# A change to a kernel

A Trainium2 kernel in raw Bass. Each change is traced through the code before it is run; then its result is given, and at the end why.

## The inputs

From the reference program:

~~~python
D_MODEL = 1024
BATCH = 1
SEQ = 512
DEPTH = 1
CHUNK = 64
Q_BLOCK = 128
TOKEN_BLOCK = 128
EPS = 1e-6
SB_HEADS = 8
SB_HEAD_DIM = 64
SB_WIDTH = SB_HEADS * SB_HEAD_DIM
MLA_HEADS = 8
MLA_NOPE_DIM = 64
MLA_ROPE_DIM = 32
MLA_QK_DIM = MLA_NOPE_DIM + MLA_ROPE_DIM
MLA_V_DIM = 64
MLA_Q_RANK = 384
MLA_KV_RANK = 256
MLA_WIDTH = MLA_HEADS * MLA_V_DIM
ROPE_THETA = 10000.0
MIX_WIDTH = SB_WIDTH + MLA_WIDTH
IN_SPLITS = (SB_WIDTH, 2 * SB_WIDTH, 3 * SB_WIDTH,
             3 * SB_WIDTH + MLA_Q_RANK,
             3 * SB_WIDTH + MLA_Q_RANK + MLA_KV_RANK)
IN_PROJ_WIDTH = 3 * SB_WIDTH + MLA_Q_RANK + MLA_KV_RANK + MLA_ROPE_DIM
PEER_HEADS = 8
PEER_N_KEYS = 128
PEER_N_EXPERTS = PEER_N_KEYS * PEER_N_KEYS
PEER_KEY_DIM = 256
PEER_HALF_DIM = PEER_KEY_DIM // 2
PEER_TOPK = 16
HEAD_DIM = 64
N_HEADS = D_MODEL // HEAD_DIM
ML_HEADS = N_HEADS // 4
FOX_HEADS = (N_HEADS - ML_HEADS) // 2
MOBA_HEADS = N_HEADS - ML_HEADS - FOX_HEADS
FOX_W = FOX_HEADS * HEAD_DIM
def setup_inputs(seed=0):
    out = dict(first_inputs(seed))
    for name, value in second_inputs(seed + 1).items():
        if name != "x":
            out[name + "_2"] = value
    return out
def setup_inputs(seed=0):
    import zlib
    import numpy as np
    out = dict(_drawn_inputs(seed))
    spreads = {}
    factors = {'attn_norm': 2.718,
     'cq_norm': 5.819,
     'ckv_norm': 3.772,
     'q_norm': 5.11,
     'k_norm': 5.144,
     'sb_out_norm': 5.322,
     'mla_out_norm': 5.332,
     'ffn_norm': 8.0,
     'peer_w_q': 5.248,
     'peer_sub_keys': 5.24,
     'peer_u': 5.77,
     'peer_v': 5.215,
     'b_ada_2': 7.261,
     'norm1_g_2': 8.0,
     'norm2_g_2': 22.819,
     'fox_f_bias_2': 25.389,
     'fox_q_g_2': 23.049,
     'fox_k_g_2': 25.532,
     'ml_conv_b_2': 64.0,
     'ml_i_bias_2': 64.0,
     'ml_f_bias_2': 43.493,
     'ml_h_g_2': 64.0,
     'moba_q_g_2': 24.601,
     'moba_k_g_2': 22.799,
     'ml_conv_w_2': 6.075}
    for name, (base, spread) in spreads.items():
        noise = np.random.default_rng([zlib.crc32(name.encode()), seed]).standard_normal(out[name].shape)
        drawn = base * np.exp(spread * noise) if base else spread * noise
        out[name] = __import__('jax').numpy.asarray(drawn.astype(out[name].dtype))
    for name, factor in factors.items():
        out[name] = (out[name] * factor).astype(out[name].dtype)
    return out
~~~

## The kernel

This version passes the check below. Parts that the changes do not touch are left out, as marked.

~~~python
from contextlib import ExitStack
import math
import numpy as np
import concourse.bass as bass
import concourse.mybir as mybir
F32 = mybir.dt.float32
F32R = mybir.dt.float32r
BF16 = mybir.dt.bfloat16
I32 = mybir.dt.int32
U32 = mybir.dt.uint32
ALU = mybir.AluOpType
ACT = mybir.ActivationFunctionType
# ... lines 13 to 15 left out
T = 512
TB = T // P
# ... lines 18 to 21 left out
SB_H, HD = 8, 64
# ... lines 23 to 29 left out
ML_H, FOX_H, MOBA_H = 4, 6, 6
SM_H = FOX_H + MOBA_H
# ... lines 32 to 43 left out
def program(nc, a, out):
    with ExitStack() as ctx:
# ... lines 46 to 50 left out
        def sem(name):
            return ctx.enter_context(nc.semaphore(name))
# ... lines 53 to 58 left out
        hT, hT_r = sb_twin("hT", [P, KD, T])
# ... lines 60 to 64 left out
        ones = sb("ones", [P, T])
# ... lines 66 to 71 left out
        GQ, GK = 2, 2 + SM_H
        gains = sb("gains", [P, GK + SM_H])
# ... lines 74 to 81 left out
        def view(start, *dims, of=None):
            n = math.prod(dims)
            assert start + n <= ARENA, (start, dims)
            ap = arena[:, start:start + n] if of is None else of[:, :]
            if len(dims) == 2:
                ap = ap.rearrange("p (a b) -> p a b", b=dims[1])
            if len(dims) == 3:
                ap = ap.rearrange("p (a b c) -> p a b c", b=dims[1], c=dims[2])
            return ap
# ... lines 91 to 125 left out
        def norm_T(tag, src, segments, dst, dstT, gain_cols=None, shift_cols=None, gain_row=None,
# ... lines 127 to 133 left out
            with nc.Block() as block:
# ... lines 135 to 143 left out
                def _(act):
# ... lines 145 to 157 left out
                    for k in range(kt):
                        act.wait_ge(turned, k + 1)
                        o, i = dstT[:, k, :], psum[k % 4][:, 0:nt * P]
                        if shift_cols is not None:
                            ins = nc.scalar.activation(o, i, ACT.Identity, scale=gain_cols(k), bias=shift_cols(k))
# ... lines 163 to 213 left out
        def attention(tag, kind, heads, K, scratch, stage, q_gain, k_gain, v, dst, mask, kbias=None,
# ... lines 215 to 217 left out
            qT, kT = view(s0 + 768, 512), view(s0 + 1280, 512)
# ... lines 219 to 236 left out
            with nc.Block() as block:
# ... lines 238 to 242 left out
                def _(pool):
                    nc.gpsimd.memset(qT[K:, :], 0.0)
                    pool.drain()
                    nc.gpsimd.memset(kT[K:, :], 0.0)
# ... lines 247 to 257 left out
                def _(pe):
# ... lines 259 to 270 left out
                    def score(h, tb):
                        n = width(tb)
                        pe.wait_ge(probs_ready, TB * h + tb + 1)
                        nc.tensor.matmul(s_ps[tb % AHEAD][:, 0:n], qT[:, tb * P:(tb + 1) * P], kT[:, 0:n],
# ... lines 275 to 346 left out
                def _(act):
# ... lines 348 to 364 left out
                    def block_of(h, tb):
                        n, b = width(tb), tb % AHEAD
                        s = s_ps[b][:, 0:n]
                        if kind == "softmax":
                            act.wait_ge(ready_for_exp, TB * h + tb + 1)
                            act.wait_ge(turned, TB * h + tb + 1)
                            nc.scalar.activation(probs[:, b, 0:n], s, ACT.Exp, bias=peak[:, tb:tb + 1],
                                                 accum_out=total[:, tb:tb + 1]).then_inc(probs_ready, 1)
                        elif kind == "mlstm":
                            act.wait_ge(scores, TB * h + tb + 1)
                            act.wait_ge(probs_ready, TB * h + tb + 1)
                            nc.scalar.activation(work[:, b, 0:n], decay_ps[b][:, 0:n], ACT.Exp,
                                                 bias=decay[1](tb, h)).then_inc(half, 1)
                        else:
# ... lines 379 to 384 left out
                            nc.scalar.activation(work[:, b, 0:n], work[:, b, 0:n], ACT.Ln,
                                                 bias=1.0).then_inc(half, 1)
# ... lines 387 to 425 left out
                def _(dve):
# ... lines 427 to 433 left out
                    def prepare(h):
                        if stage:
                            dve.wait_ge(k_turned, h + 1)
                            dve.wait_ge(scores, TB * h)
                            if k_gain is None:
                                nc.vector.tensor_copy(kT[0:K, :], k_ps[0:K, :]).then_inc(k_ready, 1)
                            elif kbias:
                                nc.vector.tensor_scalar(kT[0:K, :], k_ps[0:K, :], k_gain(h), None, ALU.mult)
                                nc.vector.tensor_copy(kT[K:K + 1, :], kbias(h)).then_inc(k_ready, 1)
                            else:
                                nc.vector.tensor_scalar(kT[0:K, :], k_ps[0:K, :], k_gain(h), None,
                                                        ALU.mult).then_inc(k_ready, 1)
                        else:
                            dve.wait_ge(scores, TB * h)
                            nc.vector.tensor_copy(kT[0:K, :], qk_T(h)[1]).then_inc(k_ready, 1)
# ... lines 449 to 530 left out
        GT = 2 * P
        U_RING, V_RING, DIAG, Q_T, SC = 0, R * D, 2 * R * D, 2 * R * D + R * P, 2 * R * D + R * P + 2 * GT
        W_Q = SC + 2 * PH * 2 * PN
# ... lines 534 to 574 left out
        with nc.Block() as block:
# ... lines 576 to 625 left out
            def _(pe):
# ... lines 627 to 629 left out
                for i in range(2):
                    nc.tensor.transpose(psum[0][0:SM_H, P + 8 + i:P + 9 + i], bias_row[0:1, i, 0:SM_H], ident[0:1, 0:1])
# ... lines 632 to 635 left out
            def _(dve):
# ... lines 637 to 664 left out
                nc.vector.tensor_copy(bias_cols[0:SM_H, :], psum[0][0:SM_H, P + 8:P + 10])
# ... lines 666 to 919 left out
        (pads_zeroed, q_turned, k_turned, q_ready, k_ready, scored, logged, ready_for_exp, probs_ready, turned, turned_out,
         summed, stored) = attention_sems
        counts_from_zero(attention_sems)
        UNITS = 4 * SB_H
        class Att:
            pass
        def att_places(group, gap, offsets, sb_kT, mla_kT, sb_qT, mla_qT, s_ps, t_ps, o_ps, k_ps, q_ps, scratch, shared):
# ... lines 927 to 929 left out
            p.kT, p.qT = (sb_kT, mla_kT), (sb_qT, mla_qT)
# ... lines 931 to 938 left out
        def due(p, slot, stage):
            at = slot - p.offsets[stage]
            u = at // p.gap
            return u + p.group * UNITS if at % p.gap == 0 and 0 <= u < UNITS else None
        def head_due(p, slot, lead):
            at = slot + lead
            n = at // (2 * p.gap)
            return n + p.group * UNITS // 2 if at % (2 * p.gap) == 0 and 0 <= n < UNITS // 2 else None
        def head_bufs(p, head):
            kind, h = head // SB_H % 2, head % SB_H
            n = len(p.kT[kind])
            return kind, h, n, p.qT[kind][head % n], p.kT[kind][head % n]
# ... lines 951 to 971 left out
        def copy_q(p, act, head):
# ... lines 973 to 976 left out
            after(act, scored, 2 * (head - n) + 2)
            nc.scalar.activation(qT[0:K, :], p.q_ps[0:K, 0:GT], ACT.Copy,
                                 scale=gains[0:K, 0:1] if kind else float(HD) ** -0.5).then_inc(q_ready, 1)
        def copy_k(p, dve, head):
            kind, h, n, _, kT = head_bufs(p, head)
# ... lines 982 to 984 left out
            after(dve, scored, 2 * (head - n) + 2)
            if kind:
                nc.vector.tensor_scalar(kT[0:K, :], p.k_ps[0:K, 0:p.n_max], gains[0:K, 1:2], None,
                                        ALU.mult).then_inc(k_ready, 1)
            else:
                nc.vector.tensor_copy(kT[0:K, :], p.k_ps[0:K, 0:p.n_max]).then_inc(k_ready, 1)
        def score(p, pe, u):
            kind, h, tb, n = unit_of(p, u)
            _, _, _, qT, kT = head_bufs(p, u // 2)
# ... lines 994 to 998 left out
            nc.tensor.matmul(s[:, 0:n], qT[:, u % 2 * P:(u % 2 + 1) * P], kT[:, 0:n], start=True, stop=False)
            nc.tensor.matmul(s[:, tb * P:n], ident_bf[:, :], (chunk_mask if kind else strict_mask)[:, :], start=False,
                             stop=True).then_inc(scored, 1)
        def log_one_plus(p, act, u):
# ... lines 1003 to 1006 left out
            act.wait_ge(scored, u + 1)
# ... lines 1008 to 1012 left out
            nc.scalar.activation(o, o, ACT.Ln, bias=1.0).then_inc(logged, 1)
        def before_exp(p, dve, u):
            kind, h, tb, n = unit_of(p, u)
            s = p.s_ps[u % len(p.s_ps)][:, 0:n]
            if kind:
                dve.wait_ge(scored, u + 1)
# ... lines 1019 to 1021 left out
            dve.wait_ge(logged, u // UNITS * (UNITS // 2) + u % UNITS + 1)
# ... lines 1023 to 1030 left out
        def exponents(p, act, u):
# ... lines 1032 to 1034 left out
            if kind:
                after(act, stored, u - 1)
                nc.scalar.activation(p.probs[:, 0:n], p.s_ps[u % len(p.s_ps)][:, 0:n], ACT.Exp, bias=peak[:, u % 2:u % 2 + 1],
# ... lines 1038 to 1040 left out
        def turn_probs(p, pe, u):
# ... lines 1042 to 1044 left out
            if p.shared and (u + 1) // 2 + 1 <= UNITS:
# ... lines 1046 to 1054 left out
        def sum_values(p, pe, u):
# ... lines 1056 to 1058 left out
            if p.shared and u // 2 + 2 <= UNITS:
# ... lines 1060 to 1086 left out
        A_SLOTS = range(-3, 2 * UNITS + 8)
# ... lines 1088 to 1238 left out
        BE = B0 + att_b.gap * UNITS + 4
# ... lines 1240 to 1284 left out
        conv_k = view(PROJ_SB + 5632, 2, T)
        log_f, m_i = view(PROJ_SB + 6656, T), view(PROJ_SB + 7168, T)
        conv_q_of = [view(Y2 + 3072, 2, GT), view(17920, 2, GT)]
        SMALL2 = Y2 + 3584
        ss_2, ml_cols = view(SMALL2, 2, 2 * SM_H), view(SMALL2 + 48, 2, 2, ML_H)
# ... lines 1290 to 1294 left out
        class Gates:
            def __init__(self, at, n):
                self.pre, self.t = view(at, GT), view(at + GT, GT)
                self.cum, self.bias, self.top, self.floor = (view(at + 2 * GT + i * n, n) for i in range(4))
        gate_of = [Gates(W_Q, GT), Gates(18432, T)]
# ... lines 1300 to 1332 left out
        g2_pre, g2_log, g2_done, g2_floor = sem("g2_pre"), sem("g2_log"), sem("g2_done"), sem("g2_floor")
        g2_turned, cols_ready = sem("g2_turned"), sem("cols_ready")
        conv_loaded, conv_summed, conv_ready = sem("conv_loaded"), sem("conv_summed"), sem("conv_ready")
# ... lines 1336 to 1339 left out
        row_moved, ones_ready = sem("row_moved"), sem("ones_ready")
# ... lines 1341 to 1358 left out
        def load_w_out_a(sync, i):
            if i < 2:
                sync.wait_ge(in2_summed, 9 + i)
            else:
                sync.wait_ge(stored, 3 * UNITS)
# ... lines 1364 to 1370 left out
        def rms_square(act, g, i):
            act.drain()
            after(act, r2_summed, 2 * g + i)
            nc.scalar.activation(squares_of[g].rearrange("p n d -> p (n d)"), proj2_of[g][:, i, 0:SM_QK],
                                 ACT.Square).then_inc(r2_squared, 1)
        def rms_reduce(dve, g, i):
            dve.wait_ge(r2_squared, 2 * g + i + 1)
            ins = nc.vector.tensor_reduce(ss_2[:, i, :], squares_of[g], AX, ALU.add)
            if i == 1:
                dve.drain()
                both = ss_2.rearrange("p b n -> p (b n)")
                ins = nc.vector.tensor_scalar(both, both, 1.0 / HD, EPS, ALU.mult, ALU.add)
            ins.then_inc(r2_summed, 1)
# ... lines 1384 to 1389 left out
        def rms_scale(dve, g, i):
            dve.wait_ge(r2_ready, g + 1)
            heads = proj2_of[g][:, i, 0:SM_QK].rearrange("p (n d) -> p n d", d=HD)
            nc.vector.tensor_tensor(heads, heads, ss_2[:, i, :].unsqueeze(2).to_broadcast([P, 2 * SM_H, HD]),
                                    ALU.mult).then_inc(r2_scaled, 1)
        def gates_add(dve, g, ps):
            nc.vector.tensor_scalar(gate_of[g].pre[0:NG, :], ps[0:NG, 0:GT], gate_bias[0:NG, 0:1], None, ALU.add)
            nc.vector.tensor_scalar(m_i[MF:MF + ML_H, g * GT:(g + 1) * GT], ps[MF:MF + ML_H, GT:2 * GT],
                                    gate_bias[MF:MF + ML_H, 1:2], None, ALU.add).then_inc(g2_pre, 1)
        def gates_log(act, g):
            pre, t = gate_of[g].pre, gate_of[g].t
# ... lines 1401 to 1405 left out
            nc.scalar.activation(t[0:NG, :], t[0:NG, :], ACT.Ln, bias=1.0).then_inc(g2_log, 1)
        def gates_sum(dve, g):
            w, n, r = gate_of[g], (g + 1) * GT, slice(MF, MF + ML_H)
            dve.wait_ge(places_ready, g + 1)
            nc.vector.tensor_scalar(w.bias[0:SM_H, 0:n], w.bias[0:SM_H, 0:n], bias_cols[0:SM_H, 1:2], None, ALU.mult)
# ... lines 1411 to 1416 left out
            nc.vector.scalar_tensor_tensor(out=w.bias[0:SM_H, 0:n], in0=w.cum[0:SM_H, 0:n], scalar=bias_cols[0:SM_H, 0:1],
                                           in1=w.bias[0:SM_H, 0:n], op0=ALU.mult, op1=ALU.add)
            nc.vector.tensor_tensor(w.bias[r, 0:n], m_i[r, 0:n], w.cum[r, 0:n], ALU.subtract)
            dve.drain()
            nc.vector.tensor_tensor_scan(w.top[r, 0:n], w.bias[r, 0:n], w.bias[r, 0:n], 0.0, ALU.max, ALU.max)
# ... lines 1422 to 1424 left out
            nc.vector.tensor_scalar(w.top[r, 0:n], w.top[r, 0:n], -1.0, None, ALU.mult).then_inc(g2_done, 1)
        def gates_floor(act, g):
            o = gate_of[g].floor[MF:MF + ML_H, g * GT:(g + 1) * GT]
            act.wait_ge(g2_done, g + 1)
            nc.scalar.activation(o, o, ACT.Exp, scale=-1.0).then_inc(g2_floor, 1)
        def gates_turn(pe, g, ps):
            r = slice(MF, MF + ML_H)
            pe.wait_ge(g2_floor, g + 1)
            for i, rows_of in enumerate((gate_of[g].top, gate_of[g].floor)):
# ... lines 1434 to 1452 left out
        def silu(act, g):
# ... lines 1454 to 1457 left out
            ins.then_inc(conv_ready, 1)
# ... lines 1459 to 1464 left out
        def gate_square(act, g):
            act.wait_ge(stored, (3 + g) * UNITS)
# ... lines 1467 to 1490 left out
        def o2_turn(pe, g, k):
            if k == 0:
                pe.wait_ge(stored, (3 + g) * UNITS)
# ... lines 1494 to 1506 left out
            if k == KD - 1:
                ins.then_inc(o2_summed, 1)
        def o2_add(dve, g, b, banks):
            tb = 2 * g + b
            dve.wait_ge(o2_summed, tb + 1)
            dve.wait_ge(g_copied, 1)
            for half in range(2):
                c = slice(half * 512, (half + 1) * 512)
                nc.vector.tensor_tensor(rows[:, tb, c], banks[half][:, :], gate_row[:, c], ALU.mult)
            dve.drain()
            nc.vector.tensor_tensor(x[:, tb, :], x[:, tb, :], rows[:, tb, :], ALU.add).then_inc(o2_added, 1)
        class Att2:
            pass
        def att2_places(g, gap, offsets, q_lead, s_ps, decay_ps, t_ps, o_ps, k_ps, q_ps, qT, kT, probs, probsT, work0, rows_in_k,
                        o_beside_s):
            p = Att2()
            p.o_beside_s = o_beside_s
            p.g, p.gap, p.offsets, p.q_lead, p.n_max = g, gap, offsets, q_lead, GT * (g + 1)
            p.s_ps, p.decay_ps, p.t_ps, p.o_ps, p.k_ps, p.q_ps = s_ps, decay_ps, t_ps, o_ps, k_ps, q_ps
            p.qT, p.kT, p.probs, p.probsT, p.work0, p.rows_in_k = qT, kT, probs, probsT, work0, rows_in_k
            p.U0, p.E0, p.H0, p.L0 = (2 + g) * UNITS, 2 * UNITS + 2 * SM_H * g, UNITS + SM_H * g, UNITS + 2 * ML_H * g
            return p
        def due2(p, slot, stage):
            at = slot - p.offsets[stage]
            return at // p.gap if at % p.gap == 0 and 0 <= at // p.gap < UNITS else None
        def head2_due(p, slot, lead):
            at = slot + lead
            return at // (2 * p.gap) if at % (2 * p.gap) == 0 and 0 <= at // (2 * p.gap) < SM_H else None
        def unit2(p, u):
            tb = 2 * p.g + u % 2
            return u // 2, tb, (tb + 1) * P, u // 2 >= SM_H
        def turn_head2(p, pe, h):
            if h == 0:
                pe.wait_ge(r2_scaled, 2 * p.g + 2)
            pe.wait_ge(q_ready, p.H0 + h)
            pe.wait_ge(k_ready, p.H0 + h)
            for b in range(2):
                ins = nc.tensor.transpose(p.q_ps[0:HD, b * P:(b + 1) * P], proj2_of[p.g][:, b, h * HD:(h + 1) * HD], ident[:, :])
            ins.then_inc(q_turned, 1)
            for tb in range(2 * p.g + 2):
                ins = nc.tensor.transpose(p.k_ps[0:HD, tb * P:(tb + 1) * P],
                                          proj2_of[tb // 2][:, tb % 2, SM_W + h * HD:SM_W + (h + 1) * HD], ident[:, :])
            ins.then_inc(k_turned, 1)
        def copy_q2(p, act, h):
            act.wait_ge(k_turned if p.o_beside_s else q_turned, p.H0 + h + 1)
            act.wait_ge(scored, p.U0 + 2 * (h - len(p.qT)) + 2 if h >= len(p.qT) else p.U0)
            nc.scalar.activation(p.qT[h % len(p.qT)][0:HD, :], p.q_ps[0:HD, 0:GT], ACT.Copy,
                                 scale=gains[0:HD, GQ + h:GQ + h + 1]).then_inc(q_ready, 1)
        def copy_k2(p, engine, scaled, h):
            engine.wait_ge(k_turned, p.H0 + h + 1)
            engine.wait_ge(scored, p.U0 + 2 * (h - len(p.kT)) + 2 if h >= len(p.kT) else p.U0)
            scaled(p.kT[h % len(p.kT)][0:HD, :], p.k_ps[0:HD, 0:p.n_max], gains[0:HD, GK + h:GK + h + 1]).then_inc(k_ready, 1)
        def scaled_dve(out, src, gain):
            return nc.vector.tensor_scalar(out, src, gain, None, ALU.mult)
        def scaled_act(out, src, gain):
            return nc.scalar.activation(out, src, ACT.Copy, scale=gain)
        def score2(p, pe, u):
            h, tb, n, ml = unit2(p, u)
            s = p.s_ps[u % 2][:, 0:n]
            t = slice(u % 2 * P, u % 2 * P + P)
            if u >= 2:
                if unit2(p, u - 2)[3]:
                    pe.wait_ge(ready_for_exp, p.U0 + u - 1)
                else:
                    pe.wait_ge(probs_ready, p.E0 + u - 1)
            if p.o_beside_s and u >= 3:
                pe.wait_ge(stored, p.U0 + u - 2)
            if ml:
                if p.o_beside_s and u > 2 * SM_H:
                    pe.wait_ge(logged, p.L0 + u - 2 * SM_H)
                j, r = (h - SM_H) // 2, slice((h - SM_H) % 2 * HD, (h - SM_H) % 2 * HD + HD)
                if h == SM_H:
                    pe.wait_ge(conv_ready, p.g + 1)
                    pe.wait_ge(g2_done, p.g + 1)
                nc.tensor.matmul(s, conv_q_of[p.g][r, j, t], conv_k[r, j, 0:n], start=True, stop=True)
                o, m = p.decay_ps[u % 2][:, 0:n], MF + h - SM_H
                nc.tensor.matmul(o, ident[MF:MF + ML_H, m:m + 1].to_broadcast([ML_H, P]), gate_of[p.g].bias[MF:MF + ML_H, 0:n],
                                 start=True, stop=False)
            else:
                o = s
# ... lines 1587 to 1594 stand in the diff
                    if h == 0:
                        pe.wait_ge(g2_done, p.g + 1)
                    nc.tensor.matmul(s, p.qT[h % len(p.qT)][0:HD, t], p.kT[h % len(p.kT)][0:HD, 0:n], start=True, stop=False)
                    nc.tensor.matmul(s, ident[0:SM_H, h:h + 1].to_broadcast([SM_H, P]), gate_of[p.g].bias[0:SM_H, 0:n],
                                     start=False, stop=False)
            nc.tensor.matmul(o[:, tb * P:n], ident_bf[:, :], causal_mask[:, :], start=False, stop=True).then_inc(scored, 1)
        def exp_decay2(p, act, u):
            h, tb, n, ml = unit2(p, u)
            if ml:
                act.wait_ge(scored, p.U0 + u + 1)
                act.wait_ge(ready_for_exp, p.U0 + u)
                act.wait_ge(cols_ready, p.g + 1)
                nc.scalar.activation(p.work0[:, 0:n], p.decay_ps[u % 2][:, 0:n], ACT.Exp,
                                     bias=ml_cols[:, 0, u % 2, h - SM_H:h - SM_H + 1]).then_inc(logged, 1)
        def before_exp2(p, dve, u):
            h, tb, n, ml = unit2(p, u)
            s = p.s_ps[u % 2][:, 0:n]
            if not ml:
                dve.wait_ge(scored, p.U0 + u + 1)
                dve.wait_ge(probs_ready, p.E0 + max(u - 1, 0))
                nc.vector.tensor_reduce(peak[:, u % 2:u % 2 + 1], s, AX, ALU.max, negate=True).then_inc(ready_for_exp, 1)
                return
            dve.wait_ge(logged, p.L0 + u - 2 * SM_H + 1)
            dve.wait_ge(turned, p.U0 + u - 1)
            nc.vector.scalar_tensor_tensor(out=p.probs[u % 2][:, 0:n], in0=s, scalar=HD ** -0.5, in1=p.work0[:, 0:n],
                                           op0=ALU.mult, op1=ALU.mult,
                                           accum_out=total2[:, u % 4:u % 4 + 1]).then_inc(ready_for_exp, 1)
        def exponents2(p, act, u):
            h, tb, n, ml = unit2(p, u)
            if not ml:
                act.wait_ge(ready_for_exp, p.U0 + u + 1)
                act.wait_ge(turned, p.U0 + max(u - 1, 0))
                act.wait_ge(stored, p.U0 + max(u - 3, 0))
                nc.scalar.activation(p.probs[u % 2][:, 0:n], p.s_ps[u % 2][:, 0:n], ACT.Exp, bias=peak[:, u % 2:u % 2 + 1],
                                     accum_out=total2[:, u % 4:u % 4 + 1]).then_inc(probs_ready, 1)
        def turn_probs2(p, pe, u):
            h, tb, n, ml = unit2(p, u)
            if ml:
                pe.wait_ge(ready_for_exp, p.U0 + u + 1)
            else:
                pe.wait_ge(probs_ready, p.E0 + u + 1)
            pe.wait_ge(turned_out, p.U0 + u)
            for j in range(tb + 1):
                ins = nc.tensor.transpose(p.t_ps[:, j * P:(j + 1) * P], p.probs[u % 2][:, j * P:(j + 1) * P], ident[:, :])
            ins.then_inc(turned, 1)
        def copy_probs2(p, engine, copy, u):
            h, tb, n, ml = unit2(p, u)
            engine.wait_ge(turned, p.U0 + u + 1)
            engine.wait_ge(summed, p.U0 + u)
            copy(p.probsT[:, 0:n], p.t_ps[:, 0:n]).then_inc(turned_out, 1)
        def sum_values2(p, pe, u):
            h, tb, n, ml = unit2(p, u)
            pe.wait_ge(turned_out, p.U0 + u + 1)
            pe.wait_ge(stored, p.U0 + u)
            if p.o_beside_s and u + 1 < UNITS:
                if unit2(p, u + 1)[3]:
                    pe.wait_ge(ready_for_exp, p.U0 + u + 2)
                else:
                    pe.wait_ge(probs_ready, p.E0 + u + 2)
            for j in range(tb + 1):
                v = (mvo_of[j // 2][:, j % 2, (h - SM_H) * HD:(h - SM_H + 1) * HD] if ml else
                     proj2_of[j // 2][:, j % 2, SM_QK + h * HD:SM_QK + (h + 1) * HD])
                ins = nc.tensor.matmul(p.o_ps[u % 2], p.probsT[:, j * P:(j + 1) * P], v, start=(j == 0), stop=(j == tb))
            ins.then_inc(summed, 1)
        def store_out2(p, dve, u):
            h, tb, n, ml = unit2(p, u)
            r, t = recip2[:, u % 4:u % 4 + 1], total2[:, u % 4:u % 4 + 1]
            dve.wait_ge(summed, p.U0 + u + 1)
            if ml:
                nc.vector.scalar_tensor_tensor(out=r, in0=t, scalar=-1.0, in1=ml_cols[:, 1, u % 2, h - SM_H:h - SM_H + 1],
                                               op0=ALU.mult, op1=ALU.max)
                dve.drain()
                nc.vector.tensor_tensor(t, t, r, ALU.max)
                dve.drain()
            nc.vector.reciprocal(r, t)
            dve.drain()
            nc.vector.tensor_scalar(rows[:, tb, h * HD:(h + 1) * HD], p.o_ps[u % 2], r, None, ALU.mult).then_inc(stored, 1)
        att2_a = att2_places(0, 3, (0, 1, 2, 3, 4, 5, 7, 8), 2, psum[4:6], [psum[7]] * 2, psum[6],
                             [psum[5][:, GT:GT + HD], psum[4][:, GT:GT + HD]], psum[7][:, GT:], psum[7],
                             [late[:, 1024:1280]], [late[:, 1280:1536]],
# ... lines 1675 to 1679 left out
        Y0 = U2 + 3 * UNITS + 6
# ... lines 1681 to 1752 left out
        def block2_act(act, slot):
# ... lines 1754 to 1768 left out
            if 7 <= slot < 7 + KD:
                k = slot - 7
                act.wait_ge(b_turned, 2 * KD + k + 1)
                nc.scalar.activation(hT_of[0][:, k, :], IN2_BANKS[k % 3][:, 0:GT], ACT.Identity, scale=mod_gain[:, k:k + 1],
                                     bias=mod[:, SH1 + k:SH1 + k + 1]).then_inc(b_copied, 1)
# ... lines 1774 to 1791 left out
            if slot == R0:
                act.wait_ge(q_summed, 4 * PH)
                rms_square(act, 0, 0)
            if slot == R0 + 2:
                rms_square(act, 0, 1)
# ... lines 1797 to 1821 left out
        def block2_dve(dve, slot):
# ... lines 1823 to 1829 left out
            if slot == R0 + 1:
                rms_reduce(dve, 0, 0)
            if slot == R0 + 3:
                rms_reduce(dve, 0, 1)
            if slot == R0 + 5:
                rms_scale(dve, 0, 0)
            if slot == R0 + 6:
                rms_scale(dve, 0, 1)
# ... lines 1838 to 1870 left out
        with nc.Block() as block:
            @block.sync
            def _(sync):
                for Q in range(1, PH + 1):
                    load_w_q(sync, Q)
                sync.wait_ge(stored, 2 * UNITS)
# ... lines 1877 to 1892 left out
            def _(pool):
# ... lines 1894 to 1900 left out
                for i in range(STEPS + 1):
                    for j in range(PK):
                        if i == 2 * PH + 5 and j == 0:
                            pool.wait_ge(q_copied, 2 * PH)
                            pool.wait_ge(sc_summed, 2 * PH)
                            nc.gpsimd.iota(gate_of[0].bias[0:SM_H, :], [[1, GT]], base=0, channel_multiplier=0,
# ... lines 1907 to 1992 left out
            def _(act):
                def share_exp(s):
                    act.wait_ge(best_ready, s + 1)
                    nc.scalar.activation(best_exp, best, ACT.Exp, bias=best_neg, accum_out=best_sum).then_inc(exp_done, 1)
# ... lines 1997 to 2010 left out
                def in_background(slot):
# ... lines 2012 to 2019 left out
                    if slot in (BE, BE + 1):
                        tb = 2 + slot - BE
                        act.wait_ge(stored, 2 * UNITS)
# ... lines 2023 to 2186 left out
                        dve.wait_ge(b_squared, 6)
                        nc.vector.tensor_scalar(stat[:, 0, 2:4], stat[:, 0, 2:4], 1.0 / D, EPS, ALU.mult,
                                                ALU.add).then_inc(b_mean, 1)
                    if slot in (N4_0 + 3, N4_0 + 4):
                        tb = 2 + slot - N4_0 - 3
                        dve.wait_ge(b_rstd, 2)
                        nc.vector.scalar_tensor_tensor(out=rows[:, tb, :], in0=x[:, tb, :], scalar=rstd[:, 0, tb:tb + 1],
                                                       in1=ffn_gain[:, :], op0=ALU.mult, op1=ALU.mult).then_inc(b_normed, 1)
                for s in range(AHEAD):
                    for c in range(2):
                        choose_half(s, c)
                    choose_pairs(s)
                    choose_places(s)
                    choose_experts(s)
                for i in range(STEPS + 1):
                    s = i + AHEAD
                    for j in range(PK):
                        if i < STEPS:
                            dot(i, j)
                            if j == PK - 1:
                                dve.drain().then_inc(pre_ready, 1)
                        if i >= 1 and j == 0:
                            weigh(i - 1)
                        if i >= 1 and j in DVE_J:
                            add_value(i - 1, j)
                        if i >= PH + 1 and i % PH == 1 and j == 0:
                            add(i // PH - 1)
                        if s < STEPS:
                            if j in (0, 2):
                                choose_half(s, j // 2)
                            if j == 4:
                                choose_pairs(s)
                            if j == 6:
                                choose_places(s)
                            if j == 8:
                                choose_experts(s)
                        in_background(i * PK + j - B0)
                        block2_dve(dve, i * PK + j - C0)
                add(TB - 1)
        hT_r_late = hT_r[:, :, :].rearrange("p k t -> p (k t)")[:, 2048:4096].rearrange("p (k t) -> p k t", t=GT)
        def h_rows_b(k, b):
            return rows_r[:, 2 + b, k * P:(k + 1) * P], hT_r_late[:, k, b * P:(b + 1) * P]
        def h_all_b(k):
            return rows_r[:, 2:4, k * P:(k + 1) * P], hT_r_late[:, k, :].rearrange("p (b t) -> p b t", t=P)
        def split_h_b(dve, k):
            return split(dve, hT_of[1][:, k, :].rearrange("p (b t) -> p b t", t=P), *h_all_b(k))
        ORDER_B = [8, 9, 2, 3, 4, 5, 6, 7, 0, 1]
        GM = KD * (2 * NG + ML_W)
        raw_at, part_at = (X2, Y2), (0, 6144)
        w_high, w_low = ([{n: view_r(at + d, KD * n) for n in (384, ML_W, 2 * NG + ML_W)} for at in part_at] for d in (3072, 0))
        w_split, loaded_by = sem("w_2_split"), [16 * 5, 16 * 5]
        def width_b(i):
            return 2 * NG + ML_W if ORDER_B[i] == 8 else TILES_2[ORDER_B[i]][1]
        def raw_b(i):
            return view(raw_at[i % 2], KD * width_b(i))
        def parts_b(i, at, n):
            return [of[i % 2][width_b(i)][:, at:at + KD * n].rearrange("p (k n) -> p k n", n=n) for of in (w_high, w_low)]
        def load_b(sync, i):
            t = ORDER_B[i]
            if t == 8:
                sync.wait_ge(gates_zeroed, 3)
                w_g, w_mq = view(raw_at[0], KD, 2 * NG), view(raw_at[0] + KD * 2 * NG, KD, ML_W)
                for c0, n, at in ((FF0, FOX_H, 0), (MF0, ML_H, MF), (MI0, ML_H, NG + MF)):
                    sync.dma_start(w_g[:, :, at:at + n], w_in_2[:, :, c0:c0 + n]).then_inc(w_2_loaded[0], 16)
                sync.dma_start(w_mq, w_in_2[:, :, MQK0:MQK0 + ML_W]).then_inc(w_2_loaded[0], 16)
                return
            after(sync, w_split, i - 1)
            c0, n = TILES_2[t]
            sync.dma_start(raw_b(i).rearrange("p (k n) -> p k n", n=n), w_in_2[:, :, c0:c0 + n]).then_inc(w_2_loaded[i % 2], 16)
        def count_b(i):
            return loaded_by[i % 2] + 16 * (i // 2 + 1 + (3 if i % 2 == 0 else 0))
        def load_first_b(sync):
            for i in range(2):
                load_b(sync, i)
        def zero_gates(pool):
            nc.gpsimd.memset(view(raw_at[0], KD, 2 * NG), 0.0).then_inc(gates_zeroed, 1)
            pool.drain()
            nc.gpsimd.iota(gate_of[1].bias[0:SM_H, :], [[1, T]], base=0, channel_multiplier=0,
                           allow_small_or_imprecise_dtypes=True).then_inc(places_ready, 1)
        norm_T("n5_", x, [(0, D)], rows, hT_of[1], gain_cols=lambda k: mod_gain[:, k:k + 1],
# ... lines 2267 to 2278 stand in the diff
            @block.tensor
            def _(pe):
                for i, t in enumerate(ORDER_B):
                    banks = psum[i % 4 * 2:i % 4 * 2 + 2]
                    pe.wait_ge(w_split, i + 1)
                    if i >= 4:
                        pe.wait_ge(in2_copied, S0 + i - 3)
                    at = KD * 2 * NG if t == 8 else 0
                    for j in range(2):
                        for k in range(KD):
                            if t == 8:
                                product(banks[0][0:NG, j * GT:(j + 1) * GT],
                                        [part[:, k, j * NG:(j + 1) * NG] for part in parts_b(i, 0, 2 * NG)], h_all_b(k),
                                        k == 0, k == KD - 1)
                    for j in range(2):
                        for k in range(KD):
                            if t >= 8:
                                ins = product(banks[9 - t][:, j * GT:(j + 1) * GT],
                                              [part[:, k, j * P:(j + 1) * P] for part in parts_b(i, at, ML_W)], h_all_b(k),
                                              k == 0, k == KD - 1)
                            else:
                                n = TILES_2[t][1]
                                ins = product(banks[j][:, 0:n], h_rows_b(k, j), [part[:, k, :] for part in parts_b(i, 0, n)],
                                              k == 0, k == KD - 1)
                    ins.then_inc(in2_summed, 1)
            @block.scalar
            def _(act):
                for i, t in enumerate(ORDER_B):
                    banks = psum[i % 4 * 2:i % 4 * 2 + 2]
                    act.wait_ge(in2_summed, S0 + i + 1)
                    if t < 8:
                        for b in range(2):
                            ins = nc.scalar.copy(proj2_dst(1, t)[:, b, :], banks[b][:, 0:TILES_2[t][1]])
                        ins.then_inc(in2_copied, 1)
                    else:
                        conv_load(act, 1, t - 8, banks[9 - t])
                        act.wait_ge(g2_pre, 2)
                        act.drain().then_inc(in2_copied, 1)
                    if i == 1:
                        gates_log(act, 1)
                    if i == 3:
                        gates_floor(act, 1)
                    if i == 4:
# ... lines 2322 to 2330 stand in the diff
            def _(dve):
                def split_b(i):
                    dve.wait_ge(w_2_loaded[i % 2], count_b(i))
                    if i >= 2:
                        dve.wait_ge(in2_summed, S0 + i - 1)
                    split(dve, raw_b(i), w_high[i % 2][width_b(i)], w_low[i % 2][width_b(i)]).then_inc(w_split, 1)
                nc.vector.tensor_copy(conv_in_of[1][:, :, 0:CONV - 1], conv_tail)
                for i in range(S0):
                    split_b(i)
                    if i == 2:
                        dve.wait_ge(in2_summed, S0 + 1)
                        gates_add(dve, 1, psum[0])
                        gates_sum(dve, 1)
                    if i == 3:
                        for j in range(2):
                            conv_sum(dve, 1, j)
# ... lines 2347 to 2360 stand in the diff
        B_SLOTS = range(-4, 2 * UNITS + 8)
# ... lines 2362 to 2373 stand in the diff
            @block.tensor
            def _(pe):
                gates_turn(pe, 1, psum[3])
                for slot in B_SLOTS:
                    if (u := due2(att2_b, slot, 6)) is not None:
                        if u == 0:
                            pe.wait_ge(cols_ready, 2)
                        sum_values2(att2_b, pe, u)
                    if (u := due2(att2_b, slot, 4)) is not None:
                        turn_probs2(att2_b, pe, u)
                    if (u := due2(att2_b, slot, 0)) is not None:
                        score2(att2_b, pe, u)
                    if (h := head2_due(att2_b, slot, 4)) is not None:
                        turn_head2(att2_b, pe, h)
            @block.scalar
            def _(act):
                for slot in B_SLOTS:
                    if (u := due2(att2_b, slot, 3)) is not None:
                        exponents2(att2_b, act, u)
                    if (u := due2(att2_b, slot, 1)) is not None:
                        exp_decay2(att2_b, act, u)
                    if (h := head2_due(att2_b, slot, 2)) is not None:
                        copy_q2(att2_b, act, h)
            @block.vector
            def _(dve):
                gates_cols(dve, 1, psum[3])
                for slot in B_SLOTS:
                    if (u := due2(att2_b, slot, 7)) is not None:
                        store_out2(att2_b, dve, u)
                    if (u := due2(att2_b, slot, 5)) is not None:
                        copy_probs2(att2_b, dve, nc.vector.tensor_copy, u)
                    if (u := due2(att2_b, slot, 2)) is not None:
                        before_exp2(att2_b, dve, u)
                    if (h := head2_due(att2_b, slot, 2)) is not None:
                        copy_k2(att2_b, dve, scaled_dve, h)
        with nc.Block() as block:
            @block.tensor
            def _(pe):
                def row_tile(k):
                    for b in range(2):
                        o2_step(pe, 1, b, k, psum[2 * b:2 * b + 2], w_out_b[0][:, k, :] if k < 6 else w_out_b[1][:, k - 6, :])
                pe.wait_ge(w_out_loaded, 96)
                for k in range(4):
                    o2_turn(pe, 1, k)
                for k in range(6):
                    pe.wait_ge(y2_copied, KD + k + 1)
                    row_tile(k)
                    if k + 4 < 6:
                        o2_turn(pe, 1, k + 4)
                for k in (6, 7):
                    o2_turn(pe, 1, k)
                for k in (6, 7):
                    pe.wait_ge(y2_copied, KD + k + 1)
                    row_tile(k)
            @block.scalar
            def _(act):
                gate_square(act, 1)
                for k in range(2):
                    o2_copy(act, 1, k)
                gate_rms(act, 1)
                for k in range(2, KD):
                    o2_copy(act, 1, k)
            @block.vector
            def _(dve):
                gate_reduce(dve, 1)
                gate_apply(dve, 1, ml_gain_b)
                for b in range(2):
                    o2_add(dve, 1, b, psum[2 * b:2 * b + 2])
        act_value = ones
        act_high, act_low = view_r(0, KF, T), view_r(KF * T, KF, T)
        GU = 2 * KF * T
        GU_SIZE = 2 * KD * P
        w_gu = [view(GU + i * GU_SIZE, KD * 2, P) for i in range(2)]
        w_gu_parts = [(view_r(GU + (2 + i) * GU_SIZE, KD * 2, P), view_r(GU + i * GU_SIZE, KD * 2, P)) for i in range(2)]
        DN_SLOTS = 4
        w_dn = view(GU + 4 * GU_SIZE, DN_SLOTS, D)
        w_dn_parts = view_r(GU, DN_SLOTS, D), view_r(GU + 4 * GU_SIZE, DN_SLOTS, D)
        silu_g = view(GU + 4 * GU_SIZE + DN_SLOTS * D, 2, T)
        gu_loaded, dn_loaded = [sem("gu_loaded0"), sem("gu_loaded1")], [sem(f"dn_loaded{i}") for i in range(DN_SLOTS)]
        gu_split, gu_summed, silu_ready, act_ready = sem("gu_split"), sem("gu_summed"), sem("silu_ready"), sem("act_ready")
        dn_split, dn_used, dn_added, stored_out = sem("dn_split"), sem("dn_used"), sem("dn_added"), sem("stored_out")
        act_f = view_r(GU + 4 * GU_SIZE + DN_SLOTS * D + 2 * T, 2, 2 * T).rearrange("p s (a t) -> p s a t", a=2)
# ... lines 2456 to 2596 left out
def kernel(**inputs):
# ... lines 2598 to 2607 left out
    out = nc.dram_tensor("out", (1, T, D), F32, kind="ExternalOutput").ap()
# ... lines 2609 to 2611 left out
~~~

## The check

Each version is built for the chip and then run in the instruction-level simulator with its race detector on. The run must end, and the outputs must be finite and agree with the reference within bounds. A version can fail by a data race, a semaphore race, a deadlock, NaN or inf, wrong values, a read of memory that it has not written, or a refusal by the build. The simulator fills memory that was never written with NaN and refuses most reads of bytes that still belong to an earlier tile. The race detector takes semaphore waits and drains, with what follows from them, as order. Queue order serves between TensorE's matmuls and transposes, except in the row-tile case below; on another engine it does not order a compute instruction's write after an earlier compute instruction's read, whatever the distance. It also counts as data races, when nothing orders them, two engines on one PSUM bank and 32-partition quadrant, reads included; two matmuls from different row tiles of one tiling mode into one bank and quadrant; and two Pool instructions in which different Q7 cores both read or both write the same 16 partitions, the cores being counted from each operand's start partition. A wait on an engine's compute instruction covers its earlier compute instructions. Most reads of SBUF or PSUM bytes last written under another tensor's name are refused, padding included.

## Change 1, to the kernel above

~~~diff
--- before.py
+++ after.py
@@ -1587,8 +1587,8 @@
                 pe.wait_ge(q_ready, p.H0 + h + 1)
                 pe.wait_ge(k_ready, p.H0 + h + 1)
                 if p.rows_in_k:
+                    pe.wait_ge(rows_moved[h % len(p.kT)], 16 * (h // len(p.kT) + 1))
                     if h == 0:
-                        pe.wait_ge(row_moved, 16 * SM_H)
                         pe.wait_ge(ones_ready, 1)
                     nc.tensor.matmul(s, p.qT[h % len(p.qT)][0:HD + 1, t], p.kT[h % len(p.kT)][0:HD + 1, 0:n], start=True, stop=False)
                 else:
@@ -2267,12 +2267,23 @@
                shift_cols=lambda k: mod[:, SH1 + k:SH1 + k + 1], loads=load_first_b, pool_part=zero_gates,
                parts=split_h_b, tbs=B_TBS)
         S0 = len(TILES_2)
-        kT_b, qT_b = view(0, SM_H, T), view(6144 + 2048, 2, GT)
+        KT_SLOTS = 4
+        rows_moved = [sem(f"row_moved{i}") for i in range(KT_SLOTS)]
+        kT_b, qT_b = view(20992, KT_SLOTS, T), view(6144 + 2048, 2, GT)
+        def move_row(sync, h):
+            if h < KT_SLOTS:
+                sync.wait_ge(conv_ready, 2)
+                sync.wait_ge(g2_done, 2)
+            else:
+                sync.wait_ge(scored, 3 * UNITS + 2 * (h - KT_SLOTS) + 2)
+            sync.dma_start(kT_b[HD:HD + 1, h % KT_SLOTS, :], gate_of[1].bias[h:h + 1, :]).then_inc(rows_moved[h % KT_SLOTS], 16)
         with nc.Block() as block:
             @block.sync
             def _(sync):
                 for i in range(2, S0):
                     load_b(sync, i)
+                for h in range(KT_SLOTS):
+                    move_row(sync, h)
             @block.gpsimd
             def _(pool):
                 nc.gpsimd.nop()
@@ -2322,9 +2333,9 @@
                         silu(act, 1)
                     if i == 5:
                         rms_square(act, 1, 0)
+                    if i == 6:
+                        rms_square(act, 1, 1)
                     if i == 7:
-                        rms_square(act, 1, 1)
-                    if i == 8:
                         rms_exp(act, 1)
                 gate_sig(act, 1)
             @block.vector
@@ -2347,14 +2358,12 @@
                     if i == 4:
                         for j in range(2, 4):
                             conv_sum(dve, 1, j)
-                    if i == 7:
-                        rms_reduce(dve, 1, 0)
-                    if i == 8:
-                        rms_reduce(dve, 1, 1)
-                for b in range(2):
-                    rms_scale(dve, 1, b)
+                    if i in (6, 7):
+                        rms_reduce(dve, 1, i - 6)
+                    if i in (8, 9):
+                        rms_scale(dve, 1, i - 8)
         att2_b = att2_places(1, 2, (0, 1, 2, 3, 4, 5, 6, 7), 2, psum[0:2], psum[6:8], psum[2], [psum[3][:, 0:HD]] * 2, psum[4], psum[5],
-                             [qT_b[:, i, :] for i in range(2)], [kT_b[:, h, :] for h in range(SM_H)],
+                             [qT_b[:, i, :] for i in range(2)], [kT_b[:, i, :] for i in range(KT_SLOTS)],
                              [view(6144 + i * T, T) for i in range(2)], view(6144 + 2 * T, T), view(6144 + 3 * T, T), True, False)
         w_out_b = [view(X2, 6, D), view(9216, 2, D)]
         ml_gain_b = view(9216 + 2 * D, ML_W)
@@ -2362,12 +2371,12 @@
         with nc.Block() as block:
             @block.sync
             def _(sync):
-                for h in range(SM_H):
-                    sync.dma_start(kT_b[HD:HD + 1, h, :], gate_of[1].bias[h:h + 1, :]).then_inc(row_moved, 16)
                 sync.dma_start(w_out_b[0][:, 0:3, :], w_out_all[:, 0:KFOX, :]).then_inc(w_out_loaded, 16)
                 sync.dma_start(w_out_b[0][:, 3:6, :], w_out_all[:, KFOX + KML:KD, :]).then_inc(w_out_loaded, 16)
                 sync.dma_start(w_out_b[1], w_out_all[:, KFOX:KFOX + KML, :]).then_inc(w_out_loaded, 16)
                 sync.dma_start(ml_gain_b, a["ml_h_g_2"].to_broadcast([P, ML_W])).then_inc(ml_gain_loaded, 16)
+                for h in range(KT_SLOTS, SM_H):
+                    move_row(sync, h)
             @block.gpsimd
             def _(pool):
                 nc.gpsimd.memset(qT_b[HD:HD + 1, :, :], 1.0).then_inc(ones_ready, 1)
~~~

### Trace

1. Hunks in order.
- score2: the single `row_moved` wait at h == 0 becomes a wait on `rows_moved[h % len(p.kT)]` for every softmax unit.
- After norm_T: `kT_b` goes from `view(0, SM_H, T)` (floats 0..6143) to `view(20992, 4, T)` (floats 20992..23039). Four semaphores and `move_row` are new, and the sync queue of the projection block moves rows 0..3.
- ACT loop: the second `rms_square` moves from i == 7 to 6, and `rms_exp` from 8 to 7.
- DVE loop: `rms_reduce` at i = 6, 7; `rms_scale` at i = 8, 9 instead of after the loop. `att2_b` gets four kT slots.
- Attention block: sync issues the w_out loads first, then rows 4..11.

2. Names. score2 uses `rows_moved` as a closure variable, assigned later in `program`. Does group 0 reach it before assignment? The use sits under `if p.rows_in_k`. The arguments ending att2_a's call are left out. With it true, the old code would have waited there for `row_moved` at 192, which only the group 1 block raises, so the passing version excludes that. For att2_b the last arguments are `True, False`: rows_in_k true, o_beside_s false.

3. Row values. `rows_moved` has four semaphores, each used by three heads. Slot 0 serves h = 0, 4, 8, with PE waits of 16, 32, 48; slot 3 serves h = 3, 7, 11 with the same values. `move_row` adds 16 per DMA. Twelve heads fill 4 x 3 exactly. The ML heads 12..15 take the `if ml` branch and wait on none.

4. Can two DMAs on one semaphore be in flight together? For h = 4, `sync.wait_ge(scored, 3 * UNITS + 2)` precedes the DMA. `scored` reaches 98 only with unit 1 of group 1, whose score2 waited for `rows_moved[0]` >= 16. So the first full count has landed and been waited for before the second DMA is issued. For h = 11: scored >= 96 + 14 + 2 = 112, which is unit 15 = head 7, second block. No intermediate count can satisfy a wait early; the Trainium skill's warning about two in-flight DMAs on one semaphore does not bite.

5. Overwriting a slot. The row of h = 4 lands on partition 64 of slot 0, last read by units 0 and 1 of head 0. Each unit's final matmul increments `scored`, and the wait covers the earlier matmuls. Rows 0..63 are written by copy_k2, which for h >= 4 waits for `p.U0 + 2 * (h - len(p.kT)) + 2`; U0 = 3 x 32 = 96, so the value is again 98 for h = 4. DMA and DVE write disjoint partitions. The reader waits on both `k_ready` and `rows_moved`. The slot count follows `len(p.kT)` in score2 and copy_k2, and `KT_SLOTS` in `move_row`; both are four.

6. Does the new wait in copy_k2 stall DVE in a cycle? copy_k2 of head h is due at slot 4h - 2, while unit 2(h - 4) + 1 is scored at slot 2(2h - 7) = 4h - 14. Head 4: slot 14 against slot 2. Head 11: 42 against 30. What DVE must do before those slots feeds PE, so no cycle forms. Sync holds only row moves after the w_out loads, and score of head 4 at slot 16 needs a row released at slot 2.

7. The source. `gate_of[1].bias` starts at 18432 + 512 + 512 = 19456 and ends at 19967. `floor` ends at 20991, one float short of kT_b, so the gates are untouched. bias is written by `gates_sum(dve, 1)`, whose last instruction raises `g2_done` to 2; the wait covers its earlier DVE instructions. The places come from `zero_gates`, before this block. Rows h >= 4 read bias in the next block, where no printed line writes it. Row shapes are both [1, 512].

8. Who else uses 20992..23039? ARENA and several places (`squares_of`, `conv_in_of`, `proj2_of`, `PROJ_SB`, `Y2`) stand in lines left out. From printed lines: conv_q_of[1] is 17920..18431, qT_b 8192..8703, probs and work 6144..8191, w_out_b[1] 9216..11263, weight parts 0..12287. None meets the new place. `gate_of[0]` starts at W_Q, which may well lie near; its group 0 use is over, and if gates_sum(1) carries a sum from it, the `g2_done` wait comes after that.

9. The early DMA is the exposed one: rows 0..3 land while the projection block still runs. `sync.wait_ge(conv_ready, 2)` sits after the group 1 silu, and transitively after the four conv_sum steps and their scratch. Still to run are rms squares, sums and scales, the copies of late tiles, and gate_sig. If squares_of[1] or proj2 lay in this range, they would collide. No printed line places them there, so the question stays without a finding.

10. No deadlock on sync in the projection block? `load_b` up to i = 9 waits for w_split of 8, reached by DVE regardless of rows. Then conv_ready 2 comes from ACT at i == 4 and g2_done 2 from DVE at i == 2. Nothing in that block waits on rows_moved.

11. RMS schedule. ACT i = 5: square (1,0) waits r2_summed >= 2, and makes r2_squared 3. DVE i = 6: split 6, then reduce (1,0) waits for 3; it needs matmul 5, whose split is done. ACT i = 6: needs matmul 6 (split 6 was issued before the reduce) and r2_summed 3, given by that reduce. DVE i = 7: split 7, reduce waits r2_squared 4, met. ACT i = 7: needs matmul 7, split already; rms_exp comes after r2_summed 4. DVE i = 8: split 8 needs in2_summed 17, then rms_scale waits r2_ready 2, given at ACT i = 7. DVE i = 9: in2_summed 18, met. In this block PE has no wait on `r2_scaled` itself; its matmuls for i = 9 need split 9, which DVE issues behind the first scale, and that scale needs only r2_ready 2, given at ACT i = 7. No cycle.

12. Data for the rms. ORDER_B puts tiles 2..5 at i = 2..5. The old first square after i = 5 already read SM_QK columns of one block, and ACT copies both blocks of a tile together, so block 1 is complete by then too. `act.drain()` precedes each square. The reuse of `squares_of[1]` is ordered by `after(act, r2_summed, 3)`. The scale writes proj2 after r2_ready, hence after ACT's copies and squares. Tiles 0 and 1 at i = 8, 9 have later places in ORDER_B than the q and k columns; the exact columns are in `proj2_dst`, left out. turn_head2 waits r2_scaled 4, and two scales bring it there.

13. Semaphores: four more, with distinct names `row_moved0`..`row_moved3`; the old `row_moved` merely stays unused. The limit in the Trainium skill is 256 per core; the total cannot be formed from the printed lines. All 65 partitions and 512 columns of each slot are written before PE reads them, and qT row 64 still rests on `ones_ready`.

14. Weighing: all the printed handshakes close. The riskiest access is the early DMA into partition 64 of 20992..23039, ordered by the `conv_ready` and `g2_done` waits; the remaining doubt is an unseen tenant of that range, which would show as a data race if nothing orders it against the row DMAs. A pass is forecast.

Verdict before the run: it passes the check (chance of passing: 73 in 100).

### Result

The version passed the check. It also gave the right result on a Trainium2 chip.

## Why change 1 passed

A near version failed with a semaphore race:

~~~text
SemaphoreRace: PE (I-17889) waits for semaphore $220 row_moved >= 16, which can be met by SP (I-17097) (incremented it to 16) and also by SP (I-17106) (incremented it to 64): on hardware the wait may pass after either.
~~~

From that version to this one:

~~~diff
--- before.py
+++ after.py
@@ -1588,5 +1588,5 @@
                 pe.wait_ge(k_ready, p.H0 + h + 1)
                 if p.rows_in_k:
-                    pe.wait_ge(row_moved, 16 * (h + 1))
+                    pe.wait_ge(rows_moved[h % len(p.kT)], 16 * (h // len(p.kT) + 1))
                     if h == 0:
                         pe.wait_ge(ones_ready, 1)
@@ -2269,4 +2269,5 @@
         S0 = len(TILES_2)
         KT_SLOTS = 4
+        rows_moved = [sem(f"row_moved{i}") for i in range(KT_SLOTS)]
         kT_b, qT_b = view(20992, KT_SLOTS, T), view(6144 + 2048, 2, GT)
         def move_row(sync, h):
@@ -2276,5 +2277,5 @@
             else:
                 sync.wait_ge(scored, 3 * UNITS + 2 * (h - KT_SLOTS) + 2)
-            sync.dma_start(kT_b[HD:HD + 1, h % KT_SLOTS, :], gate_of[1].bias[h:h + 1, :]).then_inc(row_moved, 16)
+            sync.dma_start(kT_b[HD:HD + 1, h % KT_SLOTS, :], gate_of[1].bias[h:h + 1, :]).then_inc(rows_moved[h % KT_SLOTS], 16)
         with nc.Block() as block:
             @block.sync
~~~

The place that could most easily have broken is the handshake between the row DMAs and `score2`. `move_row` issues rows 0 to 3 back to back: each call repeats the waits on `conv_ready` and `g2_done`, which row 0 has already met, and none waits for an earlier row's DMA. In the near version all four raised one semaphore, and PE waited with `pe.wait_ge(row_moved, 16 * (h + 1))`. The message shows it: the wait for 16 can be met by SP (I-17097), which brought the count to 16, and also by SP (I-17106), which brought it to 64; likely these are the moves of rows 0 and 3. The Trainium skill states the cause: a DMA's 16 increments come from engines that finish independently, so DMAs in flight on one semaphore can fill each other's count, and each in-flight slot needs its own semaphore.

This version gives each slot one: `.then_inc(rows_moved[h % KT_SLOTS], 16)`, met by `pe.wait_ge(rows_moved[h % len(p.kT)], 16 * (h // len(p.kT) + 1))`. Within a slot, rows h and h + 4 cannot be in flight together: `sync.wait_ge(scored, 3 * UNITS + 2 * (h - KT_SLOTS) + 2)` holds the later DMA until head h's two units are scored, and those units waited for row h. The same wait protects the old row from being overwritten while PE reads it.

The trace in hindsight. Steps 3 to 5 decided it: 16, 32, 48 per slot, row 4 behind `scored` 98, row 11 behind 112; these recount correctly. The slot pairs of step 6 recount correctly; its false part is "Sync holds only row moves after the w_out loads", since `ml_gain_b` is loaded there too, harmlessly. Steps 8 and 9 rested on left-out places (`squares_of`, `proj2_of`, ARENA); the pass settles the doubt about another tenant of 20992 to 23039 for the simulator, and the chip result was right. Steps 2 and 12 also leaned on left-out lines.

To carry over: when one up-front batch of DMAs, waited for by its total, becomes a ring of slots, each waited for by itself, check that slots whose DMAs can be in flight together have separate semaphores and that a slot's next DMA is issued only behind a wait implying the previous full count had landed.
